# A change to a kernel

A Trainium2 kernel in raw Bass for eight cores. Each change is traced through the code before it is run; then its result is given, and at the end why.

## The inputs

From the reference program:

~~~python
D_MODEL = 1024
BATCH = 2
SEQ = 16384
DEPTH = 2
DEC_BATCH = 8
DEC_SEQ = 16
PAST_LEN = 1024
CHUNK = 64
WINDOW = 128
N_WIN_CHUNKS = WINDOW // CHUNK
HEAD_DIM = 64
N_Q_HEADS = 8
N_KV_HEADS = 2
GROUP = N_Q_HEADS // N_KV_HEADS
ATTN_WIDTH = N_Q_HEADS * HEAD_DIM
KV_WIDTH = N_KV_HEADS * HEAD_DIM
POOL_WINDOWS = (2, 4, 8, 16)
N_POOL_GROUPS = 4
POOL_WIDTH = 512
POOL_GROUP_DIM = POOL_WIDTH // N_POOL_GROUPS
POOL_MAXW = max(POOL_WINDOWS)
POOL_HIST = POOL_MAXW - 1
N_BRANCHES = 2
IN_WIDTH = ATTN_WIDTH + 2 * KV_WIDTH + POOL_WIDTH + N_BRANCHES * D_MODEL
D_FF = 2816
CONV_WIDTH = 3
CONV_HIST = CONV_WIDTH - 1
EPS = 1e-6
NEG_INF = -1e30
kernel_name = "hybrid_streaming_swa_pool_convffn_step"
def setup_inputs(seed: int = 0) -> dict:
    key = jax.random.key(seed)
    ks = jax.random.split(key, 24)
    def nrm(k, shape, scale):
        return jax.random.normal(k, shape, jnp.float32) * scale
    return {
        'x_prompt': nrm(ks[0], (BATCH, SEQ, D_MODEL), 1.0),
        'x_sample': nrm(ks[1], (DEC_BATCH, DEC_SEQ, D_MODEL), 1.0),
        'cache_k': nrm(ks[2], (DEPTH, DEC_BATCH, WINDOW, N_KV_HEADS, HEAD_DIM), 1.0),
        'cache_v': nrm(ks[3], (DEPTH, DEC_BATCH, WINDOW, N_KV_HEADS, HEAD_DIM), 1.0),
        'state_pool': nrm(ks[4], (DEPTH, DEC_BATCH, POOL_HIST, POOL_WIDTH), 1.0),
        'state_conv': nrm(ks[5], (DEPTH, DEC_BATCH, CONV_HIST, 2 * D_FF), 1.0),
        'norm_mix': 1.0 + nrm(ks[6], (DEPTH, D_MODEL), 0.05),
        'w_in': nrm(ks[7], (DEPTH, D_MODEL, IN_WIDTH), D_MODEL ** -0.5),
        'q_norm': 1.0 + nrm(ks[8], (DEPTH, HEAD_DIM), 0.05),
        'k_norm': 1.0 + nrm(ks[9], (DEPTH, HEAD_DIM), 0.05),
        'sinks': nrm(ks[10], (DEPTH, N_Q_HEADS), 1.0),
        'w_pool': nrm(ks[11], (DEPTH, N_POOL_GROUPS, POOL_GROUP_DIM, POOL_GROUP_DIM), POOL_GROUP_DIM ** -0.5),
        'pool_scale': 1.0 + nrm(ks[12], (DEPTH, POOL_WIDTH), 0.05),
        'w_br_attn': nrm(ks[13], (DEPTH, ATTN_WIDTH, D_MODEL), ATTN_WIDTH ** -0.5),
        'w_br_pool': nrm(ks[14], (DEPTH, POOL_WIDTH, D_MODEL), POOL_WIDTH ** -0.5),
        'gate_bias': nrm(ks[15], (DEPTH, N_BRANCHES, D_MODEL), 0.01),
        'w_out': nrm(ks[16], (DEPTH, D_MODEL, D_MODEL), D_MODEL ** -0.5),
        'norm_ffn': 1.0 + nrm(ks[17], (DEPTH, D_MODEL), 0.05),
        'w_up': nrm(ks[18], (DEPTH, D_MODEL, 2 * D_FF), D_MODEL ** -0.5),
        'conv_w': nrm(ks[19], (DEPTH, CONV_WIDTH, 2 * D_FF), CONV_WIDTH ** -0.5),
        'conv_b': nrm(ks[20], (DEPTH, 2 * D_FF), 0.01),
        'w_down': nrm(ks[21], (DEPTH, D_FF, D_MODEL), D_FF ** -0.5),
    }
~~~

## The kernel

This version passes the check below. Parts that the changes do not touch are left out, as marked.

~~~python
from contextlib import ExitStack
import numpy as np
import concourse.bass as bass
import concourse.mybir as mybir
from concourse.bass_utils import run_bass_kernel_spmd
F32 = mybir.dt.float32
BF16 = mybir.dt.bfloat16
ACTF = mybir.ActivationFunctionType
ALU = mybir.AluOpType
NCORES = 8
D = 1024
KT = 8
OWN = 4096
HALO = 384
TS = 16
TP = HALO + OWN
TT = TP + TS
EPS = 1e-6
DFF = 2816
NCH = 44
NJ = 22
PVL = 222
NXS = 4
NFG = 9
FW = 480
N0 = HALO + TS
NE = 194 + TS
MIX_UNITS = [("kv", 2048), ("q", 4096), ("pin", 4096), ("eg0", 4096), ("eg1", 4096), ("eg2", 4096), ("eg3", 4096),
             ("bra", 4096), ("brp", 4096), ("out0", 4096), ("out1", 4096)]
FFN_UNITS = [(f"up{f}", 4096) for f in range(11)] + [(f"dn{u}", 4096 if u < 5 else 2048) for u in range(6)]
UNITS = MIX_UNITS + FFN_UNITS
SIZE = dict(UNITS)
NU = len(UNITS)
UIDX = {n: i for i, (n, _) in enumerate(UNITS)}
OFF_G = [0, 8]
OFF_GB = 16
OFF_PS = 32
OFF_CW = [36, 80, 124]
OFF_CB = 168
OFF_GQ = 212
OFF_GK = 213
OFF_SK = 214
class Banks:
    def __init__(self, n=8):
        self.n = n
        self.clock = 0
        self.rel = {b: b - n for b in range(n)}
        self.busy = set()
        self.old = {}
    def get(self):
        b = min((b for b in range(self.n) if b not in self.busy), key=lambda x: self.rel[x])
        self.busy.add(b)
        return b
    def pair(self):
        c = [b for b in range(0, self.n, 2) if b not in self.busy and b + 1 not in self.busy]
        if not c:
            c = [b for b in range(self.n - 1) if b not in self.busy and b + 1 not in self.busy]
        b = min(c, key=lambda x: max(self.rel[x], self.rel[x + 1]))
        self.busy |= {b, b + 1}
        return b
    def put(self, *bs):
        for b in bs:
            self.clock += 1
            self.busy.discard(b)
            self.rel[b] = self.clock
# ... lines 66 to 76 left out
    g.N, g.PE, g.samp = N0, HALO, HALO
# ... lines 78 to 81 left out
    g.tiles = [0, 128, 256]
# ... lines 83 to 88 left out
        g.N = g.PE = 384 if l == 1 and i == 1 else 512
        g.C0, g.lead0, g.samp = 0, 0, None
        g.nsegs = g.rsegs = [(0, g.N, t)]
        g.tiles = list(range(0, g.N, 128))
# ... lines 93 to 107 left out
        g.samp = i == 0
# ... lines 109 to 123 left out
    def __init__(self):
        self.n = 0
        self.ends = {}
    def take(self, ended_by, slot=None):
        if slot is None:
            slot = self.n % NXS
            self.n += 1
        prev = self.ends.get(slot)
        self.ends[slot] = (f"xs{slot}", ended_by) if ended_by[0] == "st" else ("dve_xn", ended_by)
        return slot, prev
def order_of_work(mg, fg, nm):
    sl = Slots()
    out = []
    add = out.append
    ncast = [0]
    def cast():
        if ncast[0] < len(CASTS):
            add(("cast", ncast[0]))
            ncast[0] += 1
    def load(J, p, slot=None):
        J.slot[p], prev = sl.take((J.k, 2 * p + 1), slot)
        add(("load", J, p, prev))
    def rload(g, p, slot=None):
        g.slot[p], prev = sl.take(("st", g.k, p), slot)
        add(("rload", g, p, prev))
    def loads(J):
        for p in range(4):
            load(J, p)
    def scales(J):
        add(("root", J))
        for p in range(4):
            add(("scale", J, p))
    def projections(G, pooled=True):
        parts = [[("qk", G, "k"), ("sq", G, "k")]]
        for j in range(4):
            parts.append(([("pin", G, 3 - j), ("win", G, 3 - j)] if pooled else []) + [("qk", G, j), ("rms", G, "k" if j == 0 else j - 1), ("sq", G, j)]
                         + ([("dT", G, 4 - j)] if pooled and j else []))
        vs = list(range(len(G.tiles))) + (["s"] if G.samp else [])
        parts.append([("v", G, t) for t in vs[:2]])
        parts.append([("rms", G, 3)] + [("v", G, t) for t in vs[2:]] + ([("dT", G, 0)] if pooled else [])
                     + ([("pins", G)] if G.samp else []) + [("state", G)])
        return parts
    def att(G):
        n = len(G.att)
        steps = [[] for _ in range(2 * n + 1)]
        for a in range(n):
            steps[2 * a].append(("S", G, a))
            steps[2 * a + 1].append(("PV", G, a))
            steps[2 * a + 2].insert(0, ("T", G, a))
        return steps
    def att_close(*Gs):
        A = [(G, a) for G in Gs for a in range(len(G.att))]
        steps = []
        for i in range(len(A) + 2):
            steps.append(([("T",) + A[i - 2]] if 0 <= i - 2 < len(A) else []) + ([("PV",) + A[i - 1]] if 0 <= i - 1 < len(A) else [])
                         + ([("S",) + A[i]] if i < len(A) else []))
        return steps
    def mixer(l, i, steps):
        G, last = mg[l][i], i == 8
        job = nm[l, "f", 0] if last else nm[l, "m", i + 2] if 1 <= i <= 6 else None
        steps = list(steps)
        if last:
            for n in ("up0", "up1", "up2"):
                add(("wload", l, n))
        if job is not None:
            loads(job)
        for m in range(KT):
            add(("E", G, m))
            if steps:
                out.extend(steps.pop(0))
            if m in (1, 3, 5) and 1 <= i <= 7:
                cast()
            if job is not None:
                if 1 <= m <= 4:
                    add(("stat", job, m - 1))
                if m == 5:
                    add(("fold2", job))
                if m == 6:
                    add(("fold3", job))
            if last and m in (1, 3, 5):
                add(("wload", l, f"up{(m + 5) // 2}"))
                add(("wload", l, f"up{(m + 11) // 2}"))
        if last:
            add(("wload", l, "up9"))
            add(("wload", l, "up10"))
        if job is not None:
            scales(job)
        for p in range(4):
            rload(G, p)
        add(("F", G, 0, 0))
        while steps:
            out.extend(steps.pop(0))
        add(("F", G, 0, 1))
        for c in range(4):
            add(("Fx", G, c))
        add(("F", G, 1, 0))
        for c in range(4, 8):
            add(("Fx", G, c))
    def ffn_up(l, g, mid):
        for j in range(NJ):
            add(("up", g, j, 0))
            add(("up", g, j, 1))
            if j > 0:
                add(("gelu", g, j - 1))
            mid(j)
        add(("gelu", g, NJ - 1))
        if g.last or g.samp:
            add(("cstate", g))
# ... lines 232 to 247 left out
    def head():
        G0, G1, G2 = mg[0][0:3]
        n0, n1, n2 = (nm[0, "m", i] for i in range(3))
        for p in range(4):
            add(("x2k", n0, p))
        scales(n0)
        out.extend([("qk", G0, "k"), ("sq", G0, "k")])
        out.extend([("v", G0, t) for t in (0, 1, 2, "s")])
        add(("rms", G0, "k"))
        for p in range(4):
            add(("x2k", n1, p))
        scales(n1)
        add(("xe", G0))
        out.extend([("qk", G1, "k"), ("sq", G1, "k"), ("v", G1, 0), ("v", G1, 1), ("rms", G1, "k"), ("v", G1, 2), ("v", G1, 3)])
        for p in range(4):
            load(n2, p)
        for j in (3, 2, 1, 0):
            out.extend([("pin", G0, j), ("win", G0, j)])
        for j in (3, 2, 1):
            add(("pin", G1, j))
        for p in range(4):
            add(("stat", n2, p))
            add(("dT", G0, 3 - p))
        add(("pins", G0))
        add(("state", G0))
        for j in range(4):
            out.extend([("qk", G0, j), ("rms", G0, j - 1) if j else ("wpt", 0), ("sq", G0, j)])
        add(("rms", G0, 3))
        add(("fold2", n2))
        steps = att_close(G0)
        for j in range(4):
            out.extend([("qk", G1, j)] + ([("rms", G1, j - 1)] if j else []) + [("sq", G1, j)])
            if j == 0:
                add(("fold3", n2))
            if j in (1, 3):
                out.extend(steps.pop(0))
            add(("win", G1, 3 - j))
            add(("dT", G1, 3 - j))
            if j == 2:
                add(("pin", G1, 0))
                scales(n2)
        add(("rms", G1, 3))
        out.extend([("qk", G2, "k"), ("sq", G2, "k")])
        for j in range(4):
            out.extend([("pin", G2, 3 - j), ("win", G2, 3 - j), ("qk", G2, j), ("rms", G2, "k" if j == 0 else j - 1), ("sq", G2, j)])
            if j:
                add(("dT", G2, 4 - j))
            if steps:
                out.extend(steps.pop(0))
        out.extend([("v", G2, 0), ("v", G2, 1), ("rms", G2, 3), ("v", G2, 2), ("v", G2, 3), ("dT", G2, 0)])
        for g in range(4):
            add(("fold", 0, g))
    def change():
        g = fg[0][8]
        G0, G1, G2 = mg[1][0:3]
        n0, n1, n2 = (nm[1, "m", i] for i in range(3))
# ... lines 304 to 338 left out
        load(n2, 3, 3)
        for c in range(4):
            add(("dnx", g, c))
        for p in projections(G0):
            out.extend(p)
        add(("xe", G0))
        for p in range(4):
            if p < 3:
                add(("pin", G1, 3 - p))
            add(("stat", n2, p))
        add(("wpt", 1))
        steps = att_close(G0, G1)
# ... lines 351 to 373 left out
        for f in range(4):
            add(("fold", 1, f))
    for l in range(2):
        if l == 0:
            head()
        for i in range(9):
            steps = []
            if i < 8 and (i > 0 or l == 0):
                steps = att(mg[l][i + 1])
            mixer(l, i, steps)
            if 1 <= i <= 6:
                for p in projections(mg[l][i + 2]):
# ... lines 386 to 409 left out
CASTS = [(0, n) for n, _ in FFN_UNITS] + [(1, n) for n, _ in UNITS]
BASE = 16512
END = 229344
def build(marks, final):
    nc = bass.Bass("TRN2", target_bir_lowering=False)
    def din(name, shape, dt=F32):
        return nc.dram_tensor(name, list(shape), dt, kind="ExternalInput").ap()
    def dout(name, shape, dt=F32):
        return nc.dram_tensor(name, list(shape), dt, kind="ExternalOutput").ap()
# ... lines 419 to 443 left out
    xm = [nc.dram_tensor(f"xm{l}", [KT, 128, TT], F32, kind="Internal").ap() for l in range(2)]
    x1 = nc.dram_tensor("x1", [KT, 128, TT], F32, kind="Internal").ap()
    wb = nc.dram_tensor("wb", [2 * NU, 128, 4096], BF16, kind="Internal").ap()
    with ExitStack() as es:
        off = {}
        def tile(name, shape, dt, at_):
            n = (int(np.prod(shape[1:])) * (4 if dt == F32 else 2) + 31) // 32 * 32
            off[name] = (at_, at_ + n)
            assert at_ + n <= END, name
            return nc.alloc_sbuf_tensor_at(name, list(shape), dt, offset=at_)
        top = [BASE]
        def sb(name, shape, dt):
            t = tile(name, shape, dt, top[0])
            top[0] = off[name][1]
            return t
# ... lines 459 to 474 left out
        nhl = sb("nhl", [128, 2, 512], BF16)
        sqx = [sb(f"sqx{i}", [128, 512], F32) for i in range(3)]
# ... lines 477 to 479 left out
        def mixw(n):
            wt[n] = sb("w_" + n, [128, SIZE[n]], BF16)
# ... lines 482 to 488 left out
        PT = [sb(f"PT{i}", [128, 2, 1024], BF16) for i in range(2)]
        pinb = [sb(f"pinb{i}", [128, 528], F32) for i in range(3)]
        win = [sb(f"win{i}", [128, 528], F32) for i in range(2)]
# ... lines 492 to 494 left out
        wpt = sb("wpt_s", [128, 512], BF16)
# ... lines 496 to 526 left out
        M = off["mixT"][0]
        onesf = tile("onesf", [128, 128], F32, off["aT0"][0])
        srt = [tile(f"srt{i}", [128, 512], F32, off[f"tg0{i}"][0]) for i in range(2)]
        sq = [tile(f"sq{i}", [128, 512], BF16, off[f"tg1{i}"][0]) for i in range(2)]
# ... lines 531 to 546 left out
        psb = es.enter_context(nc.psum_tensor("psb", [128, 8, 512], F32))
        def pvc(l, o, n=1):
            return pv[:, l * PVL + o: l * PVL + o + n]
        def wv(n, k):
            return wt[n][:, 0:SIZE[n]].rearrange("p (k c) -> p k c", k=k)
        mg = [mixer_groups(l) for l in range(2)]
        fg = [ffn_groups(l) for l in range(2)]
        xn, aT, dT = [xn0, xn1], [aT0, aT1], [dT0, dT1]
# ... lines 555 to 586 left out
        for l in range(2):
            for g in mg[l]:
                J = nm[l, "m", g.i] = Norm()
# ... lines 590 to 592 left out
            for g in fg[l]:
                J = nm[l, "f", g.i] = Norm()
# ... lines 595 to 597 left out
        for (l, kind, i), J in nm.items():
            J.src = ("xT" if l == 0 else "x1") if kind == "m" else f"xm{l}"
            J.A, J.B = min(s[0] for s in J.segs), max(s[1] for s in J.segs)
            J.slot = {}
        AG = order_of_work(mg, fg, nm)
        dram = {"xT": xT, "x1": x1, "xm0": xm[0], "xm1": xm[1]}
        def stored_by(src, t, n):
            if src == "xT":
                return []
            gs, segs = (mg[int(src[2])], "rsegs") if src[1] == "m" else (fg[0], "osegs")
            return [g for g in gs for (a, b, u) in (g.rsegs if segs == "rsegs" else g.osegs) if u < t + n and t < u + b - a]
        def rows(x, p, t, n):
            return x[2 * p:2 * p + 2, :, t:t + n].rearrange("k p t -> p k t")
        sems, value, bank = {}, {}, {}
        def sem(name):
            if name not in sems:
                sems[name] = es.enter_context(nc.semaphore(name))
            return sems[name]
        def up(name, key, n=1):
            value[name] = value.get(name, 0) + n
            marks[name, key] = value[name]
            return sem(name), n
        def at(name, key):
            assert not final or (name, key) in marks, (name, key)
            return sem(name), marks.get((name, key), 0)
        sq_turn = {it[1:]: i for i, it in enumerate([it for it in AG if it[0] == "sq"])}
        sq_at = list(sq_turn)
# ... lines 625 to 630 left out
        def span_of(G, c):
            return 0 if c == "k" else G.C0
        def flat(G):
            return G.i < 3
        PB = Banks()
        def pe(e):
            def take(key, *ended):
                b = PB.get()
                bank[key] = b
                old = PB.old.get(b)
                PB.old[b] = ended
                return b, old
            e.wait_ge(*at("dve_const", 0))
            for it in AG:
                k, G = it[0], it[1]
                if k == "x2k":
# ... lines 647 to 652 left out
                    for h in range(2):
                        kk = 2 * p + h
                        e.wait_ge(*at("dve_x2" if h else "act_x2", (J.k, kk)))
                        e.matmul(out=psb[:, b, J.A:J.B], lhsT=onesf[:, :], rhs=sqx[kk % 3][:, J.A:J.B],
                                 start=kk == 0, stop=kk == 7).then_inc(*up("pe_x2", (J.k, kk)))
                elif k == "root" and G.keep is None:
# ... lines 659 to 662 left out
                    e.matmul(out=psb[:, b, G.A:G.B], lhsT=ones[:, :], rhs=nhl[:, 0, G.A:G.B],
                             start=True, stop=True).then_inc(*up("pe_norm", G.k))
                elif k == "scale" and it[2] == 3:
                    PB.put(bank["n", G.k])
                elif k == "qk":
# ... lines 668 to 672 left out
                        e.wait_ge(*at(*old))
                    if G.first and c in ("k", 0):
                        e.wait_ge(*at(f"w{G.l}_{n}", G.l))
                    for kk in range(KT):
                        if c == "k":
                            e.wait_ge(*at("dve_xn", (G.k, kk)))
                        ins = e.matmul(out=psb[:, b, a:G.N], lhsT=w[:, kk, col:col + 128], rhs=G.X[:, kk, a:G.N],
                                       start=kk == 0, stop=kk == KT - 1)
                    ins.then_inc(*up("pe_qk", (G.k, c)))
                elif k == "rms":
# ... lines 683 to 688 left out
                    e.matmul(out=psb[:, b, a:G.N], lhsT=bones[:, :], rhs=sq[s][:, a:G.N],
                             start=True, stop=True).then_inc(*up("pe_rms", (G.k, c)))
                    PB.put(b)
                    PB.put(bank["qk", G.k, c])
# ... lines 693 to 704 left out
                elif k == "pin":
# ... lines 706 to 714 left out
                    for kk in range(KT):
                        ins = e.matmul(out=psb[:, b, a:G.N], lhsT=w[:, kk, j * 128:(j + 1) * 128], rhs=G.X[:, kk, a:G.N],
                                       start=kk == 0, stop=kk == KT - 1)
                    ins.then_inc(*up("pe_pin", (G.k, j)))
                    if flat(G):
                        PB.put(b)
# ... lines 721 to 743 left out
                elif k == "PV":
# ... lines 745 to 753 left out
                    if a == 0:
                        e.wait_ge(*at("dve_v", (G.k, "s" if G.samp else len(G.tiles) - 1)))
                        if G.i < 2:
                            e.wait_ge(*at("pool_ones", G.l))
# ... lines 758 to 795 left out
                elif k == "E":
# ... lines 797 to 814 left out
                    for a in (1, 0):
# ... lines 816 to 826 left out
                        if m == 0 and a == 0:
                            e.wait_ge(*at("dve_aT", (G.k, len(G.att) - 1)))
                            if G.i == 0:
                                e.wait_ge(*at(f"w{G.l}_bra", G.l))
# ... lines 831 to 893 left out
        def act(e):
# ... lines 895 to 901 left out
            for it in AG:
                k, G = it[0], it[1]
                if k == "x2k":
# ... lines 905 to 911 left out
                    e.activation(out=sqx[kk % 3][:, J.A:J.B], in_=xst[J.keep][:, kk, J.A:J.B],
                                 func=ACTF.Square).then_inc(*up("act_x2", (J.k, kk)))
                    before = ("pe_x2", (J.k, 7))
                elif k == "stat":
                    J, p = it[1:]
                    s = J.slot[p]
                    if p == 0:
                        e.wait_ge(*at(*before))
                    before = ("pool_hl", (J.k, "sub"))
                    e.wait_ge(*at(f"xs{s}", ("ld", J.k, p)))
                    if J.zero is not None:
                        e.wait_ge(*at("pool_zero", (J.k, p)))
                    for h in range(2):
                        kk = 2 * p + h
                        if kk >= 3:
                            e.wait_ge(*at("pool_x2", (J.k, kk - 2)))
                        b = 0 if kk == 0 else 1 + kk % 2
                        e.activation(out=sqx[b][:, J.A:J.B], in_=xs[s][:, h, J.A:J.B],
                                     func=ACTF.Square).then_inc(*up("act_x2", (J.k, kk)))
                elif k == "fold2":
                    e.wait_ge(*at("pool_x2", (G.k, 7)))
                    for h in range(2):
                        e.activation(out=sqx[1][64 - h * 64:128 - h * 64, G.A:G.B], in_=sqx[0][h * 64:64 + h * 64, G.A:G.B],
                                     func=ACTF.Copy).then_inc(*up("act_fold", (G.k, h)))
                elif k == "fold3":
                    e.wait_ge(*at("pool_hl", (G.k, "sub")))
                    e.activation(out=nhl[0:64, 0, G.A:G.B], in_=nhl[0:64, 1, G.A:G.B],
                                 func=ACTF.Copy).then_inc(*up("act_hl", G.k))
                elif k == "root":
                    o = psb[:, bank["n", G.k], G.A:G.B]
                    if G.keep is None:
                        e.wait_ge(*at("pe_norm", G.k))
                    else:
                        e.wait_ge(*at("pe_x2", (G.k, 7)))
# ... lines 946 to 948 left out
                elif k == "sq":
                    c = it[2]
                    a, n = span_of(G, c), sq_turn[G, c]
                    if c == "k" and G.i >= 3:
                        e.wait_ge(*at("dve_mix", (mg[G.l][G.i - 2].k, 7)))
                    if G.l == 1 and G.first and c == "k":
                        e.wait_ge(*at("pool_mul", ("0f8", NJ - 3)))
                        e.wait_ge(*at("dve_mul", ("0f8", NJ - 1)))
                    e.wait_ge(*at("pe_qk", (G.k, c)))
                    e.activation(out=sq[n % 2][:, a:G.N], in_=psb[:, bank["qk", G.k, c], a:G.N],
                                 func=ACTF.Square).then_inc(*up("act_sq", (G.k, c)))
                elif k == "rms":
                    c = it[2]
                    a, n = span_of(G, c), sq_turn[G, c]
                    if n >= 2:
                        e.wait_ge(*at("dve_qk", (sq_at[n - 2][0].k, sq_at[n - 2][1])))
                    e.wait_ge(*at("pe_rms", (G.k, c)))
                    r = srt[n % 2][:, a:G.N]
                    e.activation(out=r, in_=psb[:, bank["rms", G.k, c], a:G.N], func=ACTF.Ln, bias=epst[:, 0:1],
# ... lines 968 to 970 left out
                elif k == "pin":
# ... lines 972 to 974 left out
                    if n >= 3:
                        P, pj = pin_at[n - 3]
                        e.wait_ge(*at("dve_dT", (P.k, pj)))
                        e.wait_ge(*at("pool_ph", (P.k, pj)))
                    e.wait_ge(*at("pe_pin", (G.k, j)))
                    if G.own:
                        e.activation(out=pb[:, 16:16 + G.N], in_=psb[:, b, 0:G.N], func=ACTF.Copy).then_inc(*up("act_pin", (G.k, j)))
# ... lines 982 to 1005 left out
                elif k == "E":
# ... lines 1007 to 1010 left out
                    if m == 0 and G.i + 1 < 9:
                        e.wait_ge(*at("dve_qk", (mg[G.l][max(2, G.i + 1)].k, 3)))
                    if n >= 2:
                        P, pm = mix_at[n - 2]
# ... lines 1015 to 1042 left out
                elif k == "wload":
                    l, n = it[1:]
                    i = l * NU + UIDX[n]
                    if n == "up0":
                        e.wait_ge(*at("pe_out", (mg[l][7].k, 7)))
                        e.wait_ge(*at("dve_res", (mg[l][7].k, 7)))
                        e.wait_ge(*at("pool_ph", (mg[l][8].k, 0)))
                        for st in ("st_kp", "st_ph", "st_kn", "st_pss"):
                            e.wait_ge(*at(st, l))
                        e.wait_ge(*at("st_o32", (mg[l][8].k, 3)))
                    elif n == "up9":
                        e.wait_ge(*at("dve_mix", (mg[l][8].k, 7)))
                    elif n == "dn0":
                        e.wait_ge(*at("pe_out", (mg[l][8].k, 7)))
                    elif n in ("kv", "q", "pin"):
                        e.wait_ge(*at("pe_up", ("0f8", {"kv": 1, "q": 3, "pin": 5}[n], 1)))
                    elif n == "eg0":
                        e.wait_ge(*at("dve_xn", (mg[1][2].k, 3)))
                    elif n == "brp":
                        e.wait_ge(*at("pe_dn", ("0f8", 7)))
# ... lines 1063 to 1067 left out
                    e.wait_ge(*at("dve_dn", (G.k, m)))
                    e.dma_start(out=yT_o[m, :, G.t0 - HALO:G.t0 - HALO + G.n], in_=xs[G.slot[p]][:, 1, 0:G.n]).then_inc(
                        *up("y_act", m, 16))
        def dve(e):
            e.memset(onesf[:], 1.0 / D)
            e.memset(epst[:], EPS)
            e.memset(ones[:], 1.0 / D)
# ... lines 1075 to 1079 left out
            for it in AG:
                k, G = it[0], it[1]
                if k == "x2k":
# ... lines 1083 to 1089 left out
                    x = xst[J.keep][:, kk, J.A:J.B]
                    e.tensor_tensor(out=sqx[kk % 3][:, J.A:J.B], in0=x, in1=x, op=ALU.mult).then_inc(*up("dve_x2", (J.k, kk)))
                elif k == "scale":
                    J, p = it[1:]
                    if p == 0:
                        if J.k == "1m1":
                            e.wait_ge(*at("pe_up", ("0f8", 7, 1)))
                        if J.lead0:
                            e.memset(J.dst[:, :, 0:J.lead0], 0.0)
                        e.wait_ge(*at("act_root", J.k))
                    X, o = (xs[J.slot[p]], 0) if J.keep is None else (xst[J.keep], 2 * p)
                    for h in range(2):
                        kk = 2 * p + h
                        e.scalar_tensor_tensor(out=J.dst[:, kk, J.A:J.B], in0=X[:, o + h, J.A:J.B], scalar=pvc(J.l, OFF_G[J.ni] + kk),
                                               in1=psb[:, bank["n", J.k], J.A:J.B], op0=ALU.mult, op1=ALU.mult).then_inc(
                            *up("dve_xn", (J.k, kk)))
                elif k == "xe":
                    e.wait_ge(*at("dve_xn", (G.k, 7)))
                    e.tensor_copy(out=xE[:, :, 0:G.N - G.C0], in_=G.X[:, :, G.C0:G.N]).then_inc(*up("dve_xe", G.k))
                elif k == "rms":
                    c = it[2]
                    r, b = srt[sq_turn[G, c] % 2], bank["qk", G.k, c]
                    if c == "k" and G.i >= 3:
                        P = mg[G.l][G.i - 1]
                        e.wait_ge(*at("pe_s", (P.k, len(P.att) - 1, 1)))
                    if c == "k" and G.l == 1 and (G.samp or G.last):
                        e.wait_ge(*at("st_kn" if G.samp else "st_kp", 0))
# ... lines 1117 to 1127 left out
                elif k == "v":
# ... lines 1129 to 1131 left out
                    if t == 0 and G.i >= 3:
                        P = mg[G.l][G.i - 1]
                        e.wait_ge(*at("pe_pv", (P.k, len(P.att) - 1)))
                    if t == "s" or (G.last and t == 3):
                        if (G.l, t) != (0, "s"):
                            e.wait_ge(*at("st_o32", (G0_.k, "s") if G.l == 0 else (GL.k, 3) if t == "s" else (mg[1][0].k, "s")))
                        e.wait_ge(*at("pe_v", (G.k, t)))
                        e.tensor_copy(out=o32[0:n, :], in_=src)
# ... lines 1140 to 1208 left out
                elif k == "PV":
                    a = it[2]
                    n, pi, b = G.att[a][1], att_turn[G, a] % 2, bank["pv", G.k, a]
                    O = psb[0:n, b:b + 2, 0:260].rearrange("p g (h e) -> p g h e", h=4)
# ... lines 1213 to 1224 left out
                elif k == "T":
# ... lines 1226 to 1228 left out
                    e.wait_ge(*at("pe_t", (G.k, a)))
                    e.tensor_copy(out=G.eA[:, :, col - G.off:col - G.off + n], in_=o[:, 0:4, 0:n]).then_inc(*up("dve_aT", (G.k, a)))
                elif k == "fold":
                    l, f = it[1:]
# ... lines 1233 to 1257 left out
                elif k == "up":
# ... lines 1259 to 1261 left out
                    b = bank["up", G.k, j, h]
                    e.wait_ge(*at("act_st" if G.last or G.samp else "act_ev", (G.k, j, h)))
                    e.scalar_tensor_tensor(out=u, in0=psb[:, b, 1:1 + G.NN], scalar=pvc(G.l, OFF_CW[1] + c), in1=u,
                                           op0=ALU.mult, op1=ALU.add).then_inc(*up("dve_tap1", (G.k, j, h)))
# ... lines 1266 to 1299 left out
        for (G, j) in pin_at:
            win_first[G, j] = 1 - z
            z = win_last[G, j] = (1 - z + j) % 2
        def first_load(e, n, parts=1):
            h = SIZE[n] // parts
            for i in range(parts):
                e.dma_start(out=wt[n][:, i * h:(i + 1) * h], in_=wun[UIDX[n], :, i * h:(i + 1) * h]).then_inc(*up("w0_" + n, 0, 16))
        def pool(e):
# ... lines 1308 to 1316 left out
            first_load(e, "pin", 2)
            e.wait_ge(*at("xs1", ("ld", mg[0][2].k, 1)))
            first_load(e, "q", 2)
            e.dma_start(out=ident[:], in_=ident_d).then_inc(*up("c_ident", 0, 16))
            e.dma_start(out=kcache[:], in_=ckT_d[0]).then_inc(*up("kcache", 0, 16))
            e.dma_start(out=Vcache[:, :, 0:64], in_=cv_d[0]).then_inc(*up("Vcache", 0, 16))
            for n in ("brp", "eg0", "bra", "eg1", "eg2", "eg3"):
                first_load(e, n)
            e.wait_ge(*at("dve_xn", (mg[0][1].k, 7)))
            first_load(e, "out0")
            for it in AG:
# ... lines 1328 to 1330 left out
                    if prev:
                        e.wait_ge(*at(*prev))
                    e.memset(xs[J.slot[p]][:, :, J.zero[0]:J.zero[1]], 0.0).then_inc(*up("pool_zero", (J.k, p)))
                elif k == "stat":
                    J, p = it[1:]
                    for h in range(2):
                        kk = 2 * p + h
                        if kk == 0:
                            continue
                        e.wait_ge(*at("act_x2", (J.k, kk)))
                        if kk > 1:
                            e.wait_ge(*at("pool_x2", (J.k, kk - 1)))
                        e.tensor_tensor(out=sqx[0][:, J.A:J.B], in0=sqx[0][:, J.A:J.B], in1=sqx[1 + kk % 2][:, J.A:J.B],
                                        op=ALU.add).then_inc(*up("pool_x2", (J.k, kk)))
                elif k == "fold2":
                    A, B = G.A, G.B
                    e.wait_ge(*at("act_fold", (G.k, 1)))
                    e.tensor_tensor(out=sqx[0][:, A:B], in0=sqx[0][:, A:B], in1=sqx[1][:, A:B], op=ALU.add).then_inc(*up("pool_hl", (G.k, "sum")))
                    if G in norm_before:
                        e.wait_ge(*at("pe_norm", norm_before[G].k))
                    e.wait_ge(*at("pool_hl", (G.k, "sum")))
                    e.tensor_copy(out=nhl[:, 1, A:B], in_=sqx[0][:, A:B]).then_inc(*up("pool_hl", (G.k, "high")))
                    e.wait_ge(*at("pool_hl", (G.k, "high")))
                    e.tensor_tensor(out=nhl[:, 0, A:B], in0=sqx[0][:, A:B], in1=nhl[:, 1, A:B],
                                    op=ALU.subtract).then_inc(*up("pool_hl", (G.k, "sub")))
                elif k == "win":
                    j = it[2]
                    i = pin_turn[G, j]
                    pb, n = pinb[i % 3], G.N if G.own else G.PE - G.C0
                    if G.own:
                        P = mg[G.l][G.i - 1]
# ... lines 1362 to 1388 left out
                elif k == "E" and G.l == 0 and G.i == 0 and it[2] == 0:
                    e.wait_ge(*at("pe_s", (mg[0][1].k, len(mg[0][1].att) - 1, 1)))
                    first_load(e, "out1")
                elif k == "cast":
# ... lines 1393 to 1432 left out
                    e.memset(Vg0[:, 2, :, 64:66], 1.0)
                    e.tensor_copy(out=Vg0[:, 0:2, :, 64:66].rearrange("p t g e -> p (t g) e"),
                                  in_=hvt[:, 0:1].unsqueeze(1).to_broadcast([128, 4, 2])).then_inc(*up("pool_ones", 1))
        norm_before = {}
        js = [it[1] for it in AG if it[0] == "fold2"]
        for a, b in zip(js, js[1:]):
            norm_before[b] = a
        def sp(e):
            e.dma_start(out=pv[:, 0:PVL], in_=pvec[:, 0:PVL]).then_inc(*up("c_pv", 0, 16))
            e.dma_start(out=xst[0][:, 0:2, :], in_=x0p[0]).then_inc(*up("xst0_0", 0, 16))
# ... lines 1443 to 1550 left out
def build_nc():
    marks = {}
    build(marks, False)
    return build(marks, True)
def _fm(a, k):
    C = a.shape[1]
    return np.ascontiguousarray(a.reshape(k, 128, C).transpose(1, 0, 2)).reshape(128, k * C)
def _pack_units(w_in, w_br_attn, w_br_pool, w_out, w_up, w_down):
    out = np.zeros((2 * NU, 128, 4096), np.float32)
    def put(l, n, a):
        out[l * NU + UIDX[n], :, 0:a.shape[1]] = a
# ... lines 1562 to 1616 left out
_NC_CACHE = {}
def kernel(x_prompt, x_sample, cache_k, cache_v, state_pool, state_conv,
# ... lines 1619 to 1623 left out
    wpt = np.ascontiguousarray(f(w_pool).transpose(0, 3, 1, 2)).reshape(2, 128, 512)
    pvt = _pack_vec(f(norm_mix), f(norm_ffn), f(gate_bias), f(pool_scale), f(conv_w), f(conv_b), f(q_norm), f(k_norm), f(sinks))
    expA, expB, ident, inv_any, inv_first = _const_tables()
    B = x_prompt.shape[0]
# ... lines 1628 to 1652 left out
    R = res.results
# ... lines 1654 to 1661 left out
    def kfix(a):
        return np.ascontiguousarray(a.transpose(0, 2, 1)).reshape(2, a.shape[2], 2, 64)
    def pfix(a):
        return np.ascontiguousarray(a[:, :, :, 1:16].transpose(0, 3, 2, 1)).reshape(2, 15, 512)
    def cfix(a):
        return np.ascontiguousarray(a.transpose(0, 3, 2, 1)).reshape(2, 2, NCH * 128)
# ... lines 1668 to 1680 left out
~~~

## The check

Each version is built for the chip and then run in the instruction-level simulator with its race detector on. The run must end, and the outputs must be finite and agree with the reference within bounds. A version can fail by a data race, a semaphore race, a deadlock, NaN or inf, wrong values, a read of memory that it has not written, or a refusal by the build. The simulator fills memory that was never written with NaN and refuses most reads of bytes that still belong to an earlier tile.

## Change 1, to the kernel above

~~~diff
--- before.py
+++ after.py
@@ -154,15 +154,16 @@
         for p in range(4):
             add(("scale", J, p))
     def projections(G, pooled=True):
-        parts = [[("qk", G, "k"), ("sq", G, "k")]]
-        for j in range(4):
-            parts.append(([("pin", G, 3 - j), ("win", G, 3 - j)] if pooled else []) + [("qk", G, j), ("rms", G, "k" if j == 0 else j - 1), ("sq", G, j)]
-                         + ([("dT", G, 4 - j)] if pooled and j else []))
-        vs = list(range(len(G.tiles))) + (["s"] if G.samp else [])
-        parts.append([("v", G, t) for t in vs[:2]])
-        parts.append([("rms", G, 3)] + [("v", G, t) for t in vs[2:]] + ([("dT", G, 0)] if pooled else [])
-                     + ([("pins", G)] if G.samp else []) + [("state", G)])
-        return parts
+        vs = [("v", G, t) for t in list(range(len(G.tiles))) + (["s"] if G.samp else [])]
+        def p(j):
+            return [("pin", G, j), ("win", G, j)] if pooled else []
+        def d(j):
+            return [("dT", G, j)] if pooled else []
+        def q(c):
+            return [("qk", G, c), ("sq", G, c)]
+        return [q("k"), p(3) + q(0) + [("rms", G, "k")], p(2) + q(1) + [("rms", G, 0)], p(1) + q(2) + d(3) + [("rms", G, 1)],
+                q(3) + p(0) + d(2) + ([] if pooled else vs[:2]) + [("rms", G, 2)], (vs[:2] if pooled else []) + [("rms", G, 3)] + d(1) + vs[2:] + d(0)
+                + ([("pins", G)] if G.samp else []) + [("state", G)]]
     def att(G):
         n = len(G.att)
         steps = [[] for _ in range(2 * n + 1)]
@@ -263,38 +264,29 @@
             load(n2, p)
         for j in (3, 2, 1, 0):
             out.extend([("pin", G0, j), ("win", G0, j)])
-        for j in (3, 2, 1):
-            add(("pin", G1, j))
-        for p in range(4):
-            add(("stat", n2, p))
-            add(("dT", G0, 3 - p))
-        add(("pins", G0))
-        add(("state", G0))
-        for j in range(4):
-            out.extend([("qk", G0, j), ("rms", G0, j - 1) if j else ("wpt", 0), ("sq", G0, j)])
-        add(("rms", G0, 3))
-        add(("fold2", n2))
+        add(("dT", G0, 3))
+        for j in (3, 2, 1, 0):
+            out.extend([("pin", G1, j), ("win", G1, j), ("stat", n2, 3 - j)])
+            if j:
+                add(("dT", G0, j - 1))
+        out.extend([("pins", G0), ("state", G0), ("fold2", n2), ("wpt", 0)])
+        Q = [(G, c) for c in range(4) for G in (G0, G1)]
+        for n in range(10):
+            if n < 8:
+                out.extend([("qk",) + Q[n], ("sq",) + Q[n]])
+            if n >= 2:
+                add(("rms",) + Q[n - 2])
+            if n == 0:
+                add(("fold3", n2))
+            if n == 2:
+                scales(n2)
+            if n % 2 and n < 8:
+                add(("dT", G1, 3 - n // 2))
         steps = att_close(G0)
-        for j in range(4):
-            out.extend([("qk", G1, j)] + ([("rms", G1, j - 1)] if j else []) + [("sq", G1, j)])
-            if j == 0:
-                add(("fold3", n2))
-            if j in (1, 3):
-                out.extend(steps.pop(0))
-            add(("win", G1, 3 - j))
-            add(("dT", G1, 3 - j))
-            if j == 2:
-                add(("pin", G1, 0))
-                scales(n2)
-        add(("rms", G1, 3))
-        out.extend([("qk", G2, "k"), ("sq", G2, "k")])
-        for j in range(4):
-            out.extend([("pin", G2, 3 - j), ("win", G2, 3 - j), ("qk", G2, j), ("rms", G2, "k" if j == 0 else j - 1), ("sq", G2, j)])
-            if j:
-                add(("dT", G2, 4 - j))
+        for part in projections(G2):
+            out.extend(part)
             if steps:
                 out.extend(steps.pop(0))
-        out.extend([("v", G2, 0), ("v", G2, 1), ("rms", G2, 3), ("v", G2, 2), ("v", G2, 3), ("dT", G2, 0)])
         for g in range(4):
             add(("fold", 0, g))
     def change():
@@ -599,6 +591,7 @@
             J.src = ("xT" if l == 0 else "x1") if kind == "m" else f"xm{l}"
             J.A, J.B = min(s[0] for s in J.segs), max(s[1] for s in J.segs)
             J.slot = {}
+            J.adds = "dve" if J.k == "0m2" else "pool"
         AG = order_of_work(mg, fg, nm)
         dram = {"xT": xT, "x1": x1, "xm0": xm[0], "xm1": xm[1]}
         def stored_by(src, t, n):
@@ -917,24 +910,24 @@
                     s = J.slot[p]
                     if p == 0:
                         e.wait_ge(*at(*before))
-                    before = ("pool_hl", (J.k, "sub"))
+                    before = (f"{J.adds}_hl", (J.k, "sub"))
                     e.wait_ge(*at(f"xs{s}", ("ld", J.k, p)))
                     if J.zero is not None:
                         e.wait_ge(*at("pool_zero", (J.k, p)))
                     for h in range(2):
                         kk = 2 * p + h
                         if kk >= 3:
-                            e.wait_ge(*at("pool_x2", (J.k, kk - 2)))
+                            e.wait_ge(*at(f"{J.adds}_x2s", (J.k, kk - 2)))
                         b = 0 if kk == 0 else 1 + kk % 2
                         e.activation(out=sqx[b][:, J.A:J.B], in_=xs[s][:, h, J.A:J.B],
                                      func=ACTF.Square).then_inc(*up("act_x2", (J.k, kk)))
                 elif k == "fold2":
-                    e.wait_ge(*at("pool_x2", (G.k, 7)))
+                    e.wait_ge(*at(f"{G.adds}_x2s", (G.k, 7)))
                     for h in range(2):
                         e.activation(out=sqx[1][64 - h * 64:128 - h * 64, G.A:G.B], in_=sqx[0][h * 64:64 + h * 64, G.A:G.B],
                                      func=ACTF.Copy).then_inc(*up("act_fold", (G.k, h)))
                 elif k == "fold3":
-                    e.wait_ge(*at("pool_hl", (G.k, "sub")))
+                    e.wait_ge(*at(f"{G.adds}_hl", (G.k, "sub")))
                     e.activation(out=nhl[0:64, 0, G.A:G.B], in_=nhl[0:64, 1, G.A:G.B],
                                  func=ACTF.Copy).then_inc(*up("act_hl", G.k))
                 elif k == "root":
@@ -1068,6 +1061,32 @@
                     e.wait_ge(*at("dve_dn", (G.k, m)))
                     e.dma_start(out=yT_o[m, :, G.t0 - HALO:G.t0 - HALO + G.n], in_=xs[G.slot[p]][:, 1, 0:G.n]).then_inc(
                         *up("y_act", m, 16))
+        norm_before = {}
+        js = [it[1] for it in AG if it[0] == "fold2"]
+        for a, b in zip(js, js[1:]):
+            norm_before[b] = a
+        def add_squares(e, J, p):
+            for h in range(2):
+                kk = 2 * p + h
+                if kk == 0:
+                    continue
+                e.wait_ge(*at("act_x2", (J.k, kk)))
+                if kk > 1:
+                    e.wait_ge(*at(f"{J.adds}_x2s", (J.k, kk - 1)))
+                e.tensor_tensor(out=sqx[0][:, J.A:J.B], in0=sqx[0][:, J.A:J.B], in1=sqx[1 + kk % 2][:, J.A:J.B],
+                                op=ALU.add).then_inc(*up(f"{J.adds}_x2s", (J.k, kk)))
+        def halves_of_sum(e, J):
+            A, B = J.A, J.B
+            e.wait_ge(*at("act_fold", (J.k, 1)))
+            e.tensor_tensor(out=sqx[0][:, A:B], in0=sqx[0][:, A:B], in1=sqx[1][:, A:B],
+                            op=ALU.add).then_inc(*up(f"{J.adds}_hl", (J.k, "sum")))
+            if J in norm_before:
+                e.wait_ge(*at("pe_norm", norm_before[J].k))
+            e.wait_ge(*at(f"{J.adds}_hl", (J.k, "sum")))
+            e.tensor_copy(out=nhl[:, 1, A:B], in_=sqx[0][:, A:B]).then_inc(*up(f"{J.adds}_hl", (J.k, "high")))
+            e.wait_ge(*at(f"{J.adds}_hl", (J.k, "high")))
+            e.tensor_tensor(out=nhl[:, 0, A:B], in0=sqx[0][:, A:B], in1=nhl[:, 1, A:B],
+                            op=ALU.subtract).then_inc(*up(f"{J.adds}_hl", (J.k, "sub")))
         def dve(e):
             e.memset(onesf[:], 1.0 / D)
             e.memset(epst[:], EPS)
@@ -1103,6 +1122,10 @@
                         e.scalar_tensor_tensor(out=J.dst[:, kk, J.A:J.B], in0=X[:, o + h, J.A:J.B], scalar=pvc(J.l, OFF_G[J.ni] + kk),
                                                in1=psb[:, bank["n", J.k], J.A:J.B], op0=ALU.mult, op1=ALU.mult).then_inc(
                             *up("dve_xn", (J.k, kk)))
+                elif k == "stat" and G.adds == "dve":
+                    add_squares(e, G, it[2])
+                elif k == "fold2" and G.adds == "dve":
+                    halves_of_sum(e, G)
                 elif k == "xe":
                     e.wait_ge(*at("dve_xn", (G.k, 7)))
                     e.tensor_copy(out=xE[:, :, 0:G.N - G.C0], in_=G.X[:, :, G.C0:G.N]).then_inc(*up("dve_xe", G.k))
@@ -1331,28 +1354,10 @@
                     if prev:
                         e.wait_ge(*at(*prev))
                     e.memset(xs[J.slot[p]][:, :, J.zero[0]:J.zero[1]], 0.0).then_inc(*up("pool_zero", (J.k, p)))
-                elif k == "stat":
-                    J, p = it[1:]
-                    for h in range(2):
-                        kk = 2 * p + h
-                        if kk == 0:
-                            continue
-                        e.wait_ge(*at("act_x2", (J.k, kk)))
-                        if kk > 1:
-                            e.wait_ge(*at("pool_x2", (J.k, kk - 1)))
-                        e.tensor_tensor(out=sqx[0][:, J.A:J.B], in0=sqx[0][:, J.A:J.B], in1=sqx[1 + kk % 2][:, J.A:J.B],
-                                        op=ALU.add).then_inc(*up("pool_x2", (J.k, kk)))
-                elif k == "fold2":
-                    A, B = G.A, G.B
-                    e.wait_ge(*at("act_fold", (G.k, 1)))
-                    e.tensor_tensor(out=sqx[0][:, A:B], in0=sqx[0][:, A:B], in1=sqx[1][:, A:B], op=ALU.add).then_inc(*up("pool_hl", (G.k, "sum")))
-                    if G in norm_before:
-                        e.wait_ge(*at("pe_norm", norm_before[G].k))
-                    e.wait_ge(*at("pool_hl", (G.k, "sum")))
-                    e.tensor_copy(out=nhl[:, 1, A:B], in_=sqx[0][:, A:B]).then_inc(*up("pool_hl", (G.k, "high")))
-                    e.wait_ge(*at("pool_hl", (G.k, "high")))
-                    e.tensor_tensor(out=nhl[:, 0, A:B], in0=sqx[0][:, A:B], in1=nhl[:, 1, A:B],
-                                    op=ALU.subtract).then_inc(*up("pool_hl", (G.k, "sub")))
+                elif k == "stat" and G.adds == "pool":
+                    add_squares(e, G, it[2])
+                elif k == "fold2" and G.adds == "pool":
+                    halves_of_sum(e, G)
                 elif k == "win":
                     j = it[2]
                     i = pin_turn[G, j]
@@ -1433,10 +1438,6 @@
                     e.memset(Vg0[:, 2, :, 64:66], 1.0)
                     e.tensor_copy(out=Vg0[:, 0:2, :, 64:66].rearrange("p t g e -> p (t g) e"),
                                   in_=hvt[:, 0:1].unsqueeze(1).to_broadcast([128, 4, 2])).then_inc(*up("pool_ones", 1))
-        norm_before = {}
-        js = [it[1] for it in AG if it[0] == "fold2"]
-        for a, b in zip(js, js[1:]):
-            norm_before[b] = a
         def sp(e):
             e.dma_start(out=pv[:, 0:PVL], in_=pvec[:, 0:PVL]).then_inc(*up("c_pv", 0, 16))
             e.dma_start(out=xst[0][:, 0:2, :], in_=x0p[0]).then_inc(*up("xst0_0", 0, 16))
~~~

### Trace

1. The diff, hunk by hunk.
 - `projections`: reorders each group's `pin`/`win`/`qk`/`sq`/`rms`/`dT`/`v`. Touches PSUM bank order, `pinb` (3), `sq` (2), `srt` (2).
 - `head`: merges G1's four pins and wins with `stat` of n2 and `dT` of G0. Interleaves the q columns of G0 and G1 in `Q`, with `rms` two items behind. G2 now uses `projections(G2)`.
 - `J.adds`: "dve" for job `0m2`, otherwise "pool".
 - ACT `stat`, `fold2`, `fold3`: the semaphores become `{adds}_x2s` and `{adds}_hl`.
 - `norm_before` moves before `dve`. The helpers `add_squares` and `halves_of_sum` are added there.
 - DVE gains branches for `stat` and `fold2`. Pool keeps its own when `adds == "pool"`.

2. `J.adds` and the names. `dve_x2` already counts DVE squares in `x2k`, keyed `(J.k, kk)`. The new sums use `dve_x2s`, a separate semaphore, so the counts do not mix. Every printed wait on `pool_x2` and `pool_hl` is renamed to match its job. Each of the four semaphores has one incrementing engine. `J.adds` is set before `order_of_work` in the printed loop over the `nm` items, which covers mixer and FFN jobs alike. The naming is consistent.

3. Buffers of the sums for `0m2`. ACT writes `sqx[0]` at kk=0, `sqx[2]` at kk=1, `sqx[1]` at kk=2 and `sqx[2]` again at kk=3. The last waits for `dve_x2s` of kk=1, which read the old `sqx[2]`. At kk=7 the wait is for kk=5, again the previous user of `sqx[2]`. DVE kk=1 waits for `act_x2` of kk=1, and ACT's kk=0 square precedes it on a strict FIFO engine with in-order semaphore counts. From kk=2 DVE also waits for its own previous sum, the semaphore that the Trainium skill's Vector engine page requires for a read of a result just written by the same engine. This chain of data closes.

4. Hand-over from `0m2` to the next job. ACT's `before` becomes `("dve_hl", ("0m2", "sub"))`, so the next job's square into `sqx[0]` follows DVE's last read. Pool's write of `nhl` waits for `pe_norm` of `norm_before[J]`, the matmul that read the old `nhl`. `0m2` is the first `fold2` in the list, so it has no predecessor. All helper operands are SBUF, legal for Pool and DVE alike. `norm_before` is filled before `dve` and `pool` use it.

5. Does a DVE that now waits for ACT still move on? The new list in `head` after G0's pins is:
 - `dT(G0,3)`
 - `pin(G1,3)`, `win(G1,3)`, `stat(n2,0)`, `dT(G0,2)`
 - `pin(G1,2)`, `win(G1,2)`, `stat(n2,1)`, `dT(G0,1)`
 - `pin(G1,1)`, `win(G1,1)`, `stat(n2,2)`, `dT(G0,0)`
 - `pin(G1,0)`, `win(G1,0)`, `stat(n2,3)`
 
 Pin turns by list order: (G0,3)=0, (G0,2)=1, (G0,1)=2, (G0,0)=3, (G1,3)=4, (G1,2)=5. Three `pinb` tiles, `pinb[i % 3]`, match the look-back of 3.

6. ACT's `pin` branch reads `if n >= 3:`, `P, pj = pin_at[n - 3]`, `e.wait_ge(*at("dve_dT", (P.k, pj)))`.
 - n=3, (G0,0): waits for `dT(G0,3)`. On DVE that item is ahead of every `stat` of n2, so this wait can be met.
 - n=4, (G1,3): waits for `dT(G0,2)`, because pin 4 reuses `pinb[1]`. In the list `dT(G0,2)` comes after `stat(n2,0)`.

7. What stands between on DVE? Its new branch `elif k == "stat" and G.adds == "dve": add_squares(e, G, it[2])` runs at `stat(n2,0)`. For p=0, h=0 is skipped, and h=1 executes `e.wait_ge(*at("act_x2", (J.k, kk)))` with kk=1. DVE takes its stream in order, so `dT(G0,2)` is not reached until ACT has squared kk=1 of n2.

8. Where does ACT do that square? At `stat(n2,0)`, which in ACT's walk of the same list follows `pin(G1,3)`. ACT is also in order. The cycle is:
 - ACT `pin(G1,3)` waits for `dve_dT` of (G0,2).
 - DVE `dT(G0,2)` stands behind DVE's add of kk=1.
 - DVE's add waits for `act_x2` of ("0m2",1).
 - That square stands behind ACT `pin(G1,3)`.

 Could an earlier increment satisfy either wait? `dve_dT` of (G0,2) is the mark made at that item, beyond the one from `dT(G0,3)`. `act_x2` is also raised by `x2k`, but those marks for n0 and n1 are smaller than the mark of ("0m2",1). Neither wait is met early.

9. Why did the older order run? There, too, pin (G1,3) preceded `dT(G0,2)`, and `stat(n2,0)` stood between. But the adds were Pool's. DVE had no `stat` branch, so it walked straight to `dT(G0,2)` with no wait on `act_x2` of n2. Moving the adds onto DVE supplied the missing edge. The three lines at the start of ACT's `pin` branch are left out, and so is DVE's `dT` body. The printed names `dve_dT`, `pinb[i % 3]` and `pin_at[n - 3]` fix the roles that matter here.

10. Remaining place: `Q`, lag two. At n=2 the list has `qk Q2`, `sq Q2`, then `rms Q0`. The k items of G0 and G1 take `sq` turns 0 and 1, Q0 takes 2, Q2 takes 4. `sq[n % 2]` gives Q0 and Q2 the same tile `sq[0]`. ACT's `sq` for Q2 waits only for `pe_qk` of Q2, while PE issues `rms Q0`, which reads `sq[0]` through `rhs=sq[s]`, after `qk Q2`. Nothing printed orders that read before the overwrite. This looks like a data race, and the new square could reach the wrong sum. It lies after the pin section, beyond the cycle of step 8.

11. `projections`: q(0) precedes `rms k`, a lag of one, so at q(1) `rms k` has already been issued on PE ahead of `qk 1`, and matmuls complete in program order. `pe_qk` of column 1 therefore covers the old read of that `sq` tile. Pin (G,0) still waits for `dT(G,3)`, listed before it, so the pooled chain there closes.

12. Weighing. The cycle between ACT and DVE holds on every schedule and stands in the first layer's head, before the interleaved q section. The `sq` overwrite is real on paper but is never reached. The forecast is a hang at `pin(G1,3)`.

Verdict before the run: it deadlocks (chance of passing: 4 in 100).

### Result

The version deadlocked.

~~~text
DeadlockException: Deadlock detected!
simulate(): machine quiescent with 5 timeline(s) still parked — deadlock:
  Core 0: ACT waits for DVE, DVE waits for ACT.
  Core 0: ACT is stuck at I-21687 (EventSemaphore, just before kernel.py:974): dve_dT (Sem138) is 1 and must be >= 2. DVE I-28133 (TensorScalarPtr, kernel.py:1183) would add 1, but comes 3 instructions after I-28130, where DVE is stuck; 70 more instructions would add to it.
  Core 0: DVE is stuck at I-28130 (EventSemaphore, just before kernel.py:1076): act_x2 (Sem101) is 8 and must be >= 10. ACT I-21693 (Activation, kernel.py:922) would add 1, but comes 6 instructions after I-21687, where ACT is stuck; 271 more instructions would add to it.
  Core 0: PE is stuck at I-408 (EventSemaphore, just before kernel.py:682): act_sq (Sem108) is 2 and must be >= 3. ACT I-21729 (Activation, kernel.py:951) would add 1, but comes 42 instructions after I-21687, where ACT is stuck; 87 more instructions would add to it.
  Core 0: PL is stuck at I-34965 (EventSemaphore, just before kernel.py:1388): dve_dT (Sem138) is 1 and must be >= 2. DVE I-28133 (TensorScalarPtr, kernel.py:1183) would add 1, but comes 3 instructions after I-28130, where DVE is stuck; 70 more instructions would add to it.
  Core 0: SP is stuck at I-38183 (EventSemaphore, just before kernel.py:1511): dve_pss (Sem234) is 0 and must be >= 1. DVE I-28159 (TensorCopy, kernel.py:1192) would add 1, but comes 29 instructions after I-28130, where DVE is stuck; 1 more instruction would add to it.
~~~

## Trying a fix

Step 8 found this cycle: ACT I-21687 has `dve_dT` 1 and needs 2 at `pin(G1,3)`; DVE I-28130 has `act_x2` 8 and needs 10 at `stat(n2,0)`. `pin(G1,0)` and `dT(G1,3)` repeat it. Each required `dT` must precede the following `stat`.

~~~diff
--- before.py
+++ after.py
@@ -266,22 +266,22 @@
             out.extend([("pin", G0, j), ("win", G0, j)])
         add(("dT", G0, 3))
-        for j in (3, 2, 1, 0):
-            out.extend([("pin", G1, j), ("win", G1, j), ("stat", n2, 3 - j)])
-            if j:
-                add(("dT", G0, j - 1))
-        out.extend([("pins", G0), ("state", G0), ("fold2", n2), ("wpt", 0)])
+        for j in (3, 2, 1):
+            out.extend([("pin", G1, j), ("dT", G0, j - 1), ("stat", n2, 3 - j)])
+        out.extend([("pins", G0), ("state", G0), ("win", G1, 3), ("dT", G1, 3), ("pin", G1, 0),
+                    ("stat", n2, 3), ("fold2", n2), ("wpt", 0)])
         Q = [(G, c) for c in range(4) for G in (G0, G1)]
         for n in range(10):
+            if n >= 2:
+                add(("rms",) + Q[n - 2])
             if n < 8:
                 out.extend([("qk",) + Q[n], ("sq",) + Q[n]])
-            if n >= 2:
-                add(("rms",) + Q[n - 2])
             if n == 0:
                 add(("fold3", n2))
-            if n == 2:
+            if n == 6:
                 scales(n2)
-            if n % 2 and n < 8:
-                add(("dT", G1, 3 - n // 2))
+            if n % 2 and 1 < n < 8:
+                out.extend([("win", G1, 3 - n // 2), ("dT", G1, 3 - n // 2)])
         steps = att_close(G0)
+        out.extend(steps.pop(0))
         for part in projections(G2):
             out.extend(part)
~~~

DVE now reaches every `dT` that a `pin` needs before the next `stat`. `rms` before `qk` lets `pe_qk` cover the `sq` tile's reader, closing step 10's race. `scales(n2)` at n == 6 follows G0's last `qk`, since G2 likely shares `xn0`. One attention step moves ahead of G2, as before the change, for a likely shared query tile. Left-out waits and the new bank order remain the risk; a pass is more likely than not. Chance of passing: 77 in 100.

The patched version passed the check.

The pass, in the simulator and not on a chip, confirms that the cycle is gone. It does not prove step 10's race, nor any hunk alone. Delaying `scales(n2)` and the early `steps.pop(0)` guess at left-out lines ("likely shares `xn0`", "likely shared query tile") and may order more than needed. Before the change two attention steps, not one, stood ahead of G2's first item. Given up are the second `qk` and `sq` between an item's `sq` and its `rms`, and G1's early windows. `pin(G1,0)` still comes before `stat(n2,3)`, but now behind `pins`, `state`, `win(G1,3)` and `dT(G1,3)`.

## Why change 1 failed

The rule comes from the code: each engine walks `AG` in order behind blocking waits, so an increment that another engine waits for must not stand behind a wait that this engine can satisfy only after its own wait has passed. Before the change, Pool's ownership of the adds kept DVE free to reach `dT`. A chip executing these waits would hang too; that is not run.

The trace in hindsight. Steps 5 to 8 decided it. The result bears out step 9's reading of the left-out `pin` and `dT` lines.

Step 10's overwrite of `sq[0]` is not settled by the failing run, which stopped earlier. The failing version prints no wait for it. The patched version issues `rms` of the item two back before the new `qk`, so the wait for `pe_qk` covers the read, and its pass does not show that the overwrite was a race. Step 11's closing rests on PE order and the printed list.

To carry over. When work moves to another in-order queue, list that queue's new waits in program order and check that behind none of them stands an increment which the other engine needs before it can satisfy that wait; here, `dT(G0,2)` stood behind an add that waits for a square of ACT, and ACT needed `dT(G0,2)` before that square.
